# A change to a kernel

A Trainium2 kernel in raw Bass. Each change is traced through the code before it is run; then its result is given, and at the end why.

## The inputs

From the reference program:

~~~python
D_MODEL = 1024
BATCH = 1
SEQ = 256
DEPTH = 2
N_EVEN = (DEPTH + 1) // 2
N_ODD = DEPTH // 2
HEAD_DIM = 64
CONV_W = 3
A_W = D_MODEL // 2
B_W = D_MODEL - A_W
POOL_WINDOWS = (2, 4, 8, 16)
N_POOL = len(POOL_WINDOWS)
POOL_G = B_W // N_POOL
EV_IN_W = 3 * A_W + B_W
MIX_W = A_W + B_W
H_FOX = D_MODEL // (2 * HEAD_DIM)
H_MOBA = D_MODEL // (2 * HEAD_DIM)
H_ATT = H_FOX + H_MOBA
ATT_W = H_ATT * HEAD_DIM
OD_IN_W = 3 * ATT_W + H_FOX
ATTN_SCALE = HEAD_DIM ** -0.5
FOX_Q_BLOCK = 128
MOBA_BLOCK = 256
MOBA_TOPK = 3
MOBA_Q_CHUNK = 32
T5_BUCKETS = 32
T5_MAX_DIST = 128
FORGET_BIAS_INIT = 2.0
D_FF = 2816
RMS_EPS = 1e-6
DEPTH_2 = 1
N_SB_HEADS = 8
N_DIFF_HEADS = 4
N_DIFF_MAPS = 2 * N_DIFF_HEADS
SB_WIDTH = N_SB_HEADS * HEAD_DIM
DIFF_V_DIM = 2 * HEAD_DIM
DIFF_WIDTH = N_DIFF_HEADS * DIFF_V_DIM
DIFF_QK_WIDTH = N_DIFF_MAPS * HEAD_DIM
MIX_WIDTH = SB_WIDTH + DIFF_WIDTH
IN_PROJ_WIDTH = 3 * SB_WIDTH + 2 * DIFF_QK_WIDTH + DIFF_WIDTH
CONV_WIDTH = 3
PLE_DIM = 256
def setup_inputs(seed=0):
    out = dict(first_inputs(seed))
    for name, value in second_inputs(seed + 1).items():
        if name != "x":
            out[name + "_2"] = value
    return out
def setup_inputs(seed=0):
    import zlib
    import numpy as np
    out = dict(_drawn_inputs(seed))
    spreads = {}
    factors = {'ffn_conv_b': 5.917,
     'lambda_q1_2': 6.802,
     'lambda_k1_2': 5.757,
     'lambda_q2_2': 171.904,
     'g_subln_2': 2.678,
     'conv_b_2': 4.535,
     'g_ple_2': 24.791,
     'lambda_k2_2': 64.0}
    for name, (base, spread) in spreads.items():
        noise = np.random.default_rng([zlib.crc32(name.encode()), seed]).standard_normal(out[name].shape)
        drawn = base * np.exp(spread * noise) if base else spread * noise
        out[name] = jnp.asarray(drawn.astype(out[name].dtype))
    for name, factor in factors.items():
        out[name] = (out[name] * factor).astype(out[name].dtype)
    return out
~~~

## The kernel

This version passes the check below. Parts that the changes do not touch are left out, as marked.

~~~python
import math
from contextlib import ExitStack
import concourse.bass as bass
import numpy as np
from concourse import mybir
P = 128
SEQ = 256
D = 1024
DC = D // P
FF = 2816
FC = FF // P
HALF = FC // 2
HD = 64
HEADS = 8
PAIRS = 8
PLE = 256 // P
RING = 4
SLOT = HALF * P
SPAN = 3 * P
TAPS = 3
EPS = 1e-6
NEG = -1e30
BUCKETS = 32
TABLE = 512
ROWS = 2 * HEADS + 1
POOLS = 4
POOL_OUT = 3
WARM_UP = 22
SUBLN_KEEP = 1.0 - (0.8 - 0.6 * math.exp(0.0))
LAMBDA_INIT = 0.8 - 0.6 * math.exp(0.0)
PHASES = [("even_in", 4, DC), ("even_out", 2, DC), ("up0", 11, DC), ("down0", 4, HALF),
          ("qkv0", 6, DC), ("out0", 2, DC), ("up1", 11, DC), ("down1", 4, HALF),
          ("qkv1", 6, DC), ("out1", 2, DC), ("up2", 11, DC), ("down2", 4, HALF),
          ("ple", 2, DC + PLE)]
POOL_SLOTS = {name: (0, 2) for name, _, _ in PHASES} | {"up2": (0, 2, 3)}
VECTORS = [("mix0", DC), ("ffn0", DC), ("mix1", DC), ("ffn1", DC), ("attn2", DC), ("ffn2", DC),
           ("ple", DC), ("final", DC), ("even_taps", TAPS * 4), ("pool_scale", POOLS),
           ("taps0", TAPS * FC), ("bias0", FC), ("taps1", TAPS * FC), ("bias1", FC),
           ("taps2", TAPS * 2 * FC), ("bias2", 2 * FC), ("subln", 1), ("lambdas", 4), ("gate_bias", 1), ("mid", DC)]
MID = 4
COLUMN, VECTOR_COLUMNS = {}, 0
for _name, _n in VECTORS:
    COLUMN[_name] = VECTOR_COLUMNS
    VECTOR_COLUMNS += _n
def build_program(nc, streams, x_in, p_in, vectors_in, pool_in, gate_in, rel_in, onehot_in, count_in, out):
    f32, f32r = mybir.dt.float32, mybir.dt.float32r
    ALU, ACT, AX = mybir.AluOpType, mybir.ActivationFunctionType, mybir.AxisListType
    ds = bass.ds
    base, total = {}, 0
    for name, quads, _ in PHASES:
        base[name] = total
        total += quads
    follow = {PHASES[n][0]: PHASES[n + 1] for n in range(len(PHASES) - 1)}
    quads_of = {name: quads for name, quads, _ in PHASES}
    tiles_of = {name: tiles for name, _, tiles in PHASES}
    ys_base, n = {}, 0
    for name, chunks in (("even_in", 8), ("up0", FC), ("att0", PAIRS), ("up1", FC), ("att1", PAIRS), ("up2", FC)):
        ys_base[name] = n
        n += chunks
# ... lines 60 to 62 left out
    def before(n, *which):
        return sum(k in which for k in kinds[:n])
    def soft_before(n):
        return before(n, "moba", "fox", "diff")
    def stick_before(n):
        return before(n, "stick")
    def ahead(name, i, s):
        if isinstance(i, int) and i == quads_of[name] - 1:
            return (follow[name][0], base[follow[name][0]]) if name in follow else (None, None)
        return name, i + (base[name] + 1)
    EARLY_UNITS = 3
    early_units = [(base[name] + 1, s) for name in ("out0", "out1") for s in range(EARLY_UNITS)]
    def is_early(name, i, s):
        return isinstance(i, int) and (base[name] + i + 1, s) in early_units
    def final_unit(name, i, s):
        return isinstance(i, int) and i == quads_of[name] - 1 and s == RING - 1
    table_dram = nc.dram_tensor("table_dram", (ROWS, TABLE), f32, kind="Internal").ap()
    toeplitz_dram = nc.dram_tensor("toeplitz_dram", (ROWS, P, SEQ), f32, kind="Internal").ap()
    with ExitStack() as ctx:
        def sb(name, shape, dt=f32):
            return ctx.enter_context(nc.sbuf_tensor(name, shape, dt))
        def sem(name):
            return ctx.enter_context(nc.semaphore(name))
# ... lines 86 to 88 left out
        ps = sb("ps", [P, PLE, 2, SEQ], f32r)
        raw = sb("raw", [P, RING, SLOT])
        wh = sb("wh", [P, RING, SLOT], f32r)
        wl = sb("wl", [P, RING, SLOT], f32r)
        qkv = sb("qkv", [P, 3 * DC, SEQ])
        bias = sb("bias", [P, HEADS + 1, SEQ])
# ... lines 95 to 116 left out
        PAD = 16
# ... lines 118 to 124 left out
        def slot(n, a, b):
            return work[:, n, a:b]
        def two(n, width):
            return work[:, n, 0:2 * width].rearrange("p (c t) -> p c t", c=2)
        def halves(n):
            return work[:, n, :].rearrange("p (c t) -> p c t", c=2)
# ... lines 131 to 151 left out
        psum = ctx.enter_context(nc.psum_tensor("psum", [P, 8, 512], f32))
        proj, aux = psum[:, 0:RING, :], psum[:, RING:2 * RING, :]
        QKV_BANKS = 3
# ... lines 155 to 159 left out
        EARLY = QKV_BANKS
        def qkv_bank(u):
            return turned_banks[:, 0, 0:SEQ] if u == EARLY else psum[:, u % QKV_BANKS, 0:SEQ]
# ... lines 163 to 217 left out
        turned_read = sem("turned_read")
        relu_done = sem("relu_done")
        log1p_done = sem("log1p_done")
        soft_done = sem("soft_done")
        stick_done = sem("stick_done")
        diff_copied = sem("diff_copied")
        diff_sum = sem("diff_sum")
        diff_mean = sem("diff_mean")
        diff_guess = sem("diff_guess")
        diff_y = sem("diff_y")
        ple_in = sem("ple_in")
        ple_gate = sem("ple_gate")
        h_final = sem("h_final")
        gained = sem("gained")
        last_scale = sem("last_scale")
        out_ready = sem("out_ready")
        pool_out_ready = sem("pool_out_ready")
        stored = sem("stored")
        flat_ys = ys[:, :, :, :].rearrange("p c a t -> p (c a t)")
        def split_weights(q, s, width):
            if isinstance(q, int) and (q, s) in early_units:
                at = PAIRS * 2 * SEQ + s * 2 * width
                return flat_ys[:, at:at + width], flat_ys[:, at + width:at + 2 * width]
            return wh[:, s, 0:width], wl[:, s, 0:width]
        def unit_bank(name, i, s):
            if name == "out1" and isinstance(i, int) and i == 0 and s == RING - 1:
                return spare_bank
            return proj[:, s:s + 1, 0:SEQ]
        def column(name, m):
            if isinstance(m, int):
                return vec[:, COLUMN[name] + m:COLUMN[name] + m + 1]
            return vec[:, ds(m + COLUMN[name], 1)]
        def each_quad(engine, first, end, body, steps=None, per_quad=0):
            if end - first < 2:
                for i in range(first, end):
                    body(i)
                return
            begun = steps.n if steps else 0
            with engine.Fori(first, end) as i:
                if steps:
                    steps.base, steps.n = (i - first) * per_quad + begun, 0
                body(i)
                if steps:
                    assert steps.n == per_quad, steps.n
# ... lines 262 to 264 left out
            def __init__(self, engine, semaphore):
                self.engine, self.semaphore, self.base, self.n = engine, semaphore, 0, 0
            def mark(self, instruction):
                self.n += 1
                instruction.then_inc(self.semaphore, 1)
                return self.base + self.n
            def wait(self, value):
                self.engine.wait_ge(self.semaphore, value)
            def __call__(self, instruction):
                self.wait(self.mark(instruction))
        block = ctx.enter_context(nc.Block())
        @block.sync
        def _(sp):
            def load_unit(name, i, s):
                tiles = tiles_of[name]
                sp.dma_start(raw[:, s, 0:tiles * P], streams[name][ds(i * RING + s, 1), :, :].rearrange("u p n -> p (u n)"))\
                  .then_inc(raw_landed[s], 16)
            for n in range(4):
                sp.dma_start(h[:, 2 * n:2 * n + 2, :], x_in[:, 2 * n:2 * n + 2, :]).then_inc(x_landed[n], 16)
                if n == 0:
                    sp.dma_start(vec[:, :], vectors_in).then_inc(vectors_landed, 16)
                    load_unit("even_in", 0, 0)
            for s in range(1, RING):
                load_unit("even_in", 0, s)
            for tile, source in ((counts, count_in), (pool_w, pool_in)):
                sp.dma_start(tile, source).then_inc(pool_landed, 16)
            for name, quads, _ in PHASES:
                def load_quad(i):
                    q = i + base[name]
                    for s in range(RING):
                        sp.wait_ge(lo_ready[s], q)
                        load_unit(name, i, s)
                if name == "even_in":
                    load_quad(1)
                    for tile, source in ((p_raw, p_in), (onehot, onehot_in), (rel, rel_in), (gate_w[:, :, :], gate_in)):
                        sp.dma_start(tile, source).then_inc(consts_landed, 16)
                each_quad(sp, 2 if name == "even_in" else 0, quads, load_quad)
            def store(first, end):
                sp.dma_start(out[:, first:end, :], h[:, first:end, :]).then_inc(stored, 16)
# ... lines 304 to 311 left out
        def _(pool):
            steps = Steps(pool, pool_step)
            def split_phase(name, first, end, slots=None):
                tiles = tiles_of[name]
                def split_quad(i):
                    q = i + base[name]
                    for s in slots or POOL_SLOTS[name]:
                        pool.wait_ge(hi_ready, q * RING + s + 1)
                        high, low = split_weights(q, s, tiles * P)
                        nc.gpsimd.tensor_tensor(low, raw[:, s, 0:tiles * P], high.bitcast(f32), ALU.subtract)\
                          .then_inc(lo_ready[s], 1)
# ... lines 323 to 325 left out
                else:
                    each_quad(pool, first, end, split_quad)
            def pick(out_ap, compare, fill, at, pattern, per_row):
                return nc.gpsimd.affine_select(out=out_ap, in_=out_ap, compare_op=compare, fill=fill, base=at, pattern=pattern,
                                               channel_multiplier=per_row)
            split_phase("even_in", 0, 1, slots=(2,))
            nc.gpsimd.memset(neg_ones[:, :], -1.0)
            nc.gpsimd.memset(not_past[:, :], 0.0)
            nc.gpsimd.memset(neg_tri[:, :], -1.0)
            nc.gpsimd.memset(ident[:, :], 0.0)
            steps(nc.gpsimd.memset(sel[:, :, :], 0.0))
            split_phase("even_in", 1, 2)
            pick(ident[:, :], ALU.not_equal, 1.0, 0, [[-1, P]], 1)
            pick(neg_tri[:, :], ALU.is_ge, 0.0, 0, [[-1, P]], 1)
            pick(not_past[:, :], ALU.is_gt, NEG, 0, [[1, P]], -1)
            split_phase("even_in", 2, 3)
            steps(pick(sel[:, :, :], ALU.not_equal, HD ** 0.5, 0, [[-1, HEADS], [0, P]], 1))
            split_phase("even_in", 3, 4)
            pick(sel[:, :, :], ALU.not_equal, HD ** 0.5, -HD, [[-1, HEADS], [0, P]], 1).then_inc(masks_ready, 1)
            for name, quads, _ in PHASES[1:]:
                split_phase(name, 0, quads)
            pool.wait_ge(gained, POOL_OUT)
# ... lines 348 to 351 left out
        def _(act):
            steps = Steps(act, act_step)
            def round_unit(q, s, tiles):
                act.wait_ge(raw_landed[s], (q + 1) * 16)
                if not isinstance(q, int) or q >= 1 and (q, s) not in early_units:
                    act.wait_ge(units_done, q * RING + s - 3)
                nc.scalar.activation(split_weights(q, s, tiles * P)[0], raw[:, s, 0:tiles * P], ACT.Copy).then_inc(hi_ready, 1)
            def round_ahead(name, i, s):
                target, q = ahead(name, i, s)
                if target:
                    round_unit(q, s, tiles_of[target])
            def phase(name, body):
                last = quads_of[name] - 1
                each_quad(act, 0, last, lambda i: body(i))
                body(last)
            def wait_square(n, m):
                act.wait_ge(square_used, m + (DC * n - 1))
            def square_chunk(m, parity):
                nc.scalar.activation(square[:, parity:parity + 1, :], h[:, ds(m, 1), :], ACT.Square).then_inc(square_ready, 1)
            def norm_chunk(n, m, parity):
                wait_square(n, m)
                nc.scalar.activation(xs[:, ds(m, 1), 0, :], h[:, ds(m, 1), :], ACT.Identity,
                                     scale=column(VECTORS[n][0], m)).then_inc(xh_ready, 1)
                if n == MID:
                    nc.scalar.activation(mid_square[:, parity:parity + 1, :], h[:, ds(m, 1), :], ACT.Square, scale=column("mid", m))
                square_chunk(m, parity)
            def norm_root(n):
                if n < 7:
                    nc.scalar.preload_act_table(ACT.Sqrt)
                act.wait_ge(stat_ready, n + 1)
                if n == MID:
                    act.wait_ge(mid_mean, 1)
                    nc.scalar.activation(root, mid_sum, ACT.Sqrt).then_inc(root_ready, 1)
                    nc.scalar.activation(mid_rms, stat, ACT.Sqrt, bias=eps[:, :], scale=1.0 / D).then_inc(mid_root, 1)
                else:
                    nc.scalar.activation(root, stat, ACT.Sqrt, bias=eps[:, :], scale=1.0 / D).then_inc(root_ready, 1)
# ... lines 388 to 399 left out
            def side_input():
                act.wait_ge(consts_landed, 4 * 16)
                nc.scalar.activation(gate_s[:, 0, :, :], gate_w[:, :, :], ACT.Copy)
                nc.scalar.activation(ps[:, :, 0, :], p_raw, ACT.Copy).then_inc(ph_ready, 1)
                act.wait_ge(lam_sum, 1)
                nc.scalar.activation(lam[:, 2:4], aux[:, 1, 0:2], ACT.Exp).then_inc(lam_exp, 1)
            def round_ys(chunk, source, scale=1.0, func=ACT.Copy):
                nc.scalar.activation(ys[:, chunk, 0, :], source, func, scale=scale).then_inc(yh_ready, 1)
            for j in range(quads_of["even_in"]):
                for s in range(RING):
                    round_ahead("even_in", j, s)
                act.wait_ge(pooled, j + 1)
                round_ys(2 * j, aux[:, 0, 0:SEQ], scale=column("pool_scale", j), func=ACT.Identity)
# ... lines 413 to 418 left out
            def residual_out(name, n):
                def body(i):
                    for s in range(RING):
                        final = final_unit(name, i, s)
                        if not final and not is_early(name, i, s):
                            round_ahead(name, i, s)
                        act.wait_ge(bank_read, (i + base[name]) * RING + s + 1)
                        norm_chunk(n, i * RING + s, s % 2)
                        if final:
                            round_ahead(name, i, s)
                phase(name, body)
            def residual_down(name, n):
                def body(i):
                    for s in range(RING):
                        final = final_unit(name, i, s)
                        if not final:
                            round_ahead(name, i, s)
                        if s >= 2:
                            act.wait_ge(bank_read, (i + base[name]) * RING + 2 * (s - 1))
                            norm_chunk(n, i * 2 + (s - 2), s - 2)
                        if final:
                            round_ahead(name, i, s)
                phase(name, body)
            def up(name, layer, func, chunks, both):
                taps, bias_name = f"taps{layer}", f"bias{layer}"
                def last_tap(target, padded, chunk):
                    nc.scalar.activation(target, padded[:, 2:2 + SEQ], ACT.Identity, bias=column(bias_name, chunk),
                                         scale=column(taps, chunk + 2 * chunks)).then_inc(conv_begun, 1)
                def round_product(p, c):
                    act.wait_ge(inner_ready, p + (layer * FC + 1))
                    nc.scalar.activation(ys[:, ds(p, 1), 0, :], up_a[:, c:c + 1, :], ACT.Copy).then_inc(yh_ready, 1)
                def body(i):
                    q = i + base[name]
                    begins = isinstance(i, int) and i == 0
                    for c in range(2):
                        p = i * 2 + c
                        round_ahead(name, i, 2 * c)
                        if begins and c == 0:
                            nc.scalar.preload_act_table(func)
                        act.wait_ge(bank_read, q * RING + 2 * c + 1)
                        last_tap(up_a[:, c, :], up_u[:, c, :], p)
                        if not (begins and c == 0):
                            round_product(p - 1, 1 - c)
                        round_ahead(name, i, 2 * c + 1)
                        act.wait_ge(conv_ready, p + (layer * FC + 1))
                        nc.scalar.activation(up_s[:, c, :], up_a[:, c, :], func).then_inc(gated, 1)
                        if both:
                            act.wait_ge(bank_read, q * RING + 2 * c + 2)
                            last_tap(up_v[:, c, :], up_g[:, c, :], p + FC)
# ... lines 468 to 472 left out
            def attention(layer, name, out_name):
                order = pairs[layer]
                def log1p(n):
                    N = PAIRS * layer + n
                    act.wait_ge(relu_done, stick_before(N) + 1)
                    steps(nc.scalar.activation(stick_l, score_banks[:, :, 0:SPAN], ACT.Abs, scale=HD ** -0.5))
                    steps(nc.scalar.activation(stick_l, stick_l, ACT.Exp, scale=-1.0))
                    nc.scalar.activation(stick_l, stick_l, ACT.Ln, bias=1.0).then_inc(log1p_done, 1)
                def softmax_exp(n):
                    N = PAIRS * layer + n
                    act.wait_ge(logits_done, soft_before(N) + 1)
                    e = scores_sb[n % 2]
                    for half in range(2):
                        for b, (a, z) in enumerate(((0, P), (P, SPAN))):
                            at = 2 * b + half
                            last = nc.scalar.activation(e[:, half, a:z], e[:, half, a:z], ACT.Exp,
                                                        bias=row_max[:, n % 2, at:at + 1],
                                                        accum_out=row_sum[:, n % 2, at:at + 1])
                    last.then_inc(exp_done, 1)
                def copy_turned(n):
                    N = PAIRS * layer + n
# ... lines 494 to 505 left out
                def round_out(n):
                    N = PAIRS * layer + n
                    act.wait_ge(pv_done, N + 1)
                    if order[n][0] != "diff":
                        round_ys(n, out_bank)
                        return
                    if n >= 2:
                        act.wait_ge(ys_ready, ys_base["att1"] + n - 1)
                    nc.scalar.activation(diff_o[n % 2], out_bank, ACT.Copy)
                    nc.scalar.activation(diff_sq, out_bank, ACT.Square).then_inc(diff_copied, 1)
                def diff_root(n):
                    act.wait_ge(diff_mean, n + 1)
                    steps(nc.scalar.activation(diff_r, diff_x, ACT.Ln))
                    nc.scalar.activation(diff_r, diff_r, ACT.Exp, scale=-0.5).then_inc(diff_guess, 1)
                def is_diff(n):
                    return 0 <= n < PAIRS and order[n][0] == "diff"
                def round_next(u):
                    round_ahead(name, u // RING, u % RING)
                def gate_logs():
                    act.wait_ge(fgate_in, 1)
                    steps(nc.scalar.activation(gate_l, gate_z, ACT.Abs))
                    steps(nc.scalar.activation(gate_l, gate_l, ACT.Exp, scale=-1.0))
                    nc.scalar.activation(gate_l, gate_l, ACT.Ln, bias=1.0).then_inc(fgate_log, 1)
                for j in range(PAIRS + 2):
# ... lines 530 to 534 left out
                    if j >= PAIRS:
                        round_out(j - 2)
                    if 0 <= j - 1 < PAIRS and not late:
                        softmax_exp(j - 1)
                    if j < PAIRS:
# ... lines 540 to 557 left out
            def load_bias(layer):
                act.dma_start(bias[:, 0:HEADS, :], toeplitz_dram[layer * HEADS:(layer + 1) * HEADS].rearrange("h p k -> p h k"))\
                   .then_inc(bias_landed, 16)
# ... lines 561 to 582 left out
            norm_root(5)
            up("up2", 2, ACT.Gelu_apprx_tanh, 2 * FC, True)
            residual_down("down2", 6)
            norm_root(6)
            nc.scalar.preload_act_table(ACT.Sigmoid)
            for i in range(quads_of["ple"]):
                for s in range(RING):
# ... lines 590 to 597 left out
                    square_chunk(m, m % 2)
                    nc.scalar.activation(h[:, m, :], h[:, m, :], ACT.Identity, scale=column("final", m)).then_inc(gained, 1)
            norm_root(7)
        @block.vector
        def _(dve):
            steps = Steps(dve, dve_step)
            def split_unit(q, s, tiles):
                dve.wait_ge(hi_ready, q * RING + s + 1)
                high, low = split_weights(q, s, tiles * P)
                nc.vector.tensor_tensor(low, raw[:, s, 0:tiles * P], high.bitcast(f32), ALU.subtract).then_inc(lo_ready[s], 1)
            def split_ahead(name, i, s):
                target, q = ahead(name, i, s)
                if target and s not in POOL_SLOTS[target]:
                    split_unit(q, s, tiles_of[target])
            def phase(name, body, per_quad=0):
                last = quads_of[name] - 1
                each_quad(dve, 0, last, lambda i: body(i), steps, per_quad)
                body(last)
            def norm_low(n, m):
                dve.wait_ge(xh_ready, m + (DC * n + 1))
                nc.vector.scalar_tensor_tensor(xs[:, ds(m, 1), 1, :], h[:, ds(m, 1), :], column(VECTORS[n][0], m),
                                               xs[:, ds(m, 1), 0, :].bitcast(f32), ALU.mult, ALU.subtract).then_inc(xl_ready, 1)
            def add_square(n, m, parity):
                dve.wait_ge(square_ready, m + (DC * n + 1))
                dve.wait_ge(square_used, m + DC * n)
                if n == MID:
                    nc.vector.tensor_tensor(mid_acc[:, :], mid_acc[:, :], mid_square[:, parity, :], ALU.add)
                nc.vector.tensor_tensor(acc[:, :], acc[:, :], square[:, parity, :], ALU.add).then_inc(square_used, 1)
            def norm_scale(n):
                if n == MID:
                    dve.wait_ge(stat_ready, n + 1)
                    steps(nc.vector.tensor_scalar(mid_sum, stat, EPS / D, EPS * EPS, ALU.mult, ALU.add))
                    nc.vector.scalar_tensor_tensor(mid_sum, mid_stat, 1.0 / D, mid_sum, ALU.mult, ALU.add).then_inc(mid_mean, 1)
                dve.wait_ge(root_ready, n + 1)
                steps(nc.vector.reciprocal(rstd[:, :], root))
            def scaled(out_ap, s, q):
                dve.wait_ge(units_done, q * RING + s + 1)
                return nc.vector.tensor_tensor(out_ap, proj[:, s, 0:SEQ], rstd[:, :], ALU.mult)
            def low_ys(chunk, source, name, count):
                dve.wait_ge(yh_ready, count + (ys_base[name] + 1))
                nc.vector.tensor_tensor(ys[:, chunk, 1, :], source, ys[:, chunk, 0, :].bitcast(f32), ALU.subtract)\
                  .then_inc(ys_ready, 1)
            def tap(out_ap, padded, taps, chunk, chunks, k):
                return nc.vector.scalar_tensor_tensor(out_ap, padded[:, k:k + SEQ], column(taps, chunk + k * chunks), out_ap,
                                                      ALU.mult, ALU.add)
# ... lines 643 to 649 left out
            L = COLUMN["lambdas"]
# ... lines 651 to 659 left out
            norm_scale(0)
            for padded, width in ((pool_u, PAD), (pool_a, PAD), (pool_b, PAD), (even_cv, TAPS - 1)):
                last = nc.vector.memset(padded[:, 0:width], 0.0)
            steps(last)
            def small_work():
                A, M = COLUMN["attn2"], COLUMN["mid"]
                nc.vector.tensor_tensor(vec[:, A:A + DC], vec[:, A:A + DC], vec[:, M:M + DC], ALU.mult)
                dve.wait_ge(ph_ready, 1)
                nc.vector.tensor_tensor(gate_s[:, 1, :, :], gate_w[:, :, :], gate_s[:, 0, :, :].bitcast(f32), ALU.subtract)
                nc.vector.tensor_tensor(ps[:, :, 1, :], p_raw, ps[:, :, 0, :].bitcast(f32), ALU.subtract).then_inc(ps_ready, 1)
                dve.wait_ge(table_sum, 1)
                nc.vector.tensor_copy(table, aux[0:ROWS, 2, :]).then_inc(table_ready, 1)
                dve.wait_ge(lam_exp, 1)
                steps(nc.vector.tensor_tensor(lam[:, 4:5], lam[:, 3:4], lam[:, 2:3], ALU.subtract))
                nc.vector.tensor_scalar(lam[:, 5:6], lam[:, 4:5], -LAMBDA_INIT, None, ALU.add)
                nc.vector.tensor_scalar(lam[:, 6:7], column("subln", 0), SUBLN_KEEP, None, ALU.mult)
            for j in range(quads_of["even_in"]):
                scaled(pool_u[:, PAD:PAD + SEQ], 0, j).then_inc(bank_read, 1)
                dve.wait_ge(bank_read, RING * j + 1)
                window, source = 1, pool_u
                for target in (pool_a, pool_b, pool_a, pool_b)[:j + 1]:
                    steps(nc.vector.tensor_tensor(target[:, PAD:PAD + SEQ], source[:, PAD:PAD + SEQ],
                                                  source[:, PAD - window:PAD - window + SEQ], ALU.add))
                    window, source = 2 * window, target
                if j == 0:
                    dve.wait_ge(pool_landed, 2 * 16)
                steps(nc.vector.tensor_tensor(source[:, PAD:2 * PAD], source[:, PAD:2 * PAD], counts[:, j, :], ALU.mult))
                if j >= 1:
                    dve.wait_ge(pooled, j)
                nc.vector.scalar_tensor_tensor(even_p, source[:, PAD:PAD + SEQ], 1.0 / window, pool_u[:, PAD:PAD + SEQ],
                                               ALU.mult, ALU.subtract).then_inc(pooled_in, 1)
                scaled(even_c, 1, j).then_inc(bank_read, 1)
                split_ahead("even_in", j, 1)
                scaled(even_a, 2, j).then_inc(bank_read, 1)
                dve.wait_ge(bank_read, RING * j + 3)
                steps(nc.vector.tensor_tensor(even_cv[:, 2:2 + SEQ], even_c, even_a, ALU.mult))
                steps(nc.vector.tensor_scalar(even_a, even_cv[:, 2:2 + SEQ], column("even_taps", j + 2 * 4), None, ALU.mult))
                steps(tap(even_a, even_cv, "even_taps", j, 4, 1))
                steps(tap(even_a, even_cv, "even_taps", j, 4, 0))
                scaled(even_b, 3, j).then_inc(bank_read, 1)
                dve.wait_ge(bank_read, RING * j + 4)
                nc.vector.tensor_tensor(even_y, even_a, even_b, ALU.mult).then_inc(even_ready, 1)
                if j < quads_of["even_in"] - 1:
                    split_ahead("even_in", j, 3)
                dve.wait_ge(yh_ready, 2 * j + 1)
                nc.vector.scalar_tensor_tensor(ys[:, 2 * j, 1, :], aux[:, 0, 0:SEQ], column("pool_scale", j),
                                               ys[:, 2 * j, 0, :].bitcast(f32), ALU.mult, ALU.subtract).then_inc(ys_ready, 1)
                low_ys(2 * j + 1, even_y, "even_in", 2 * j + 1)
                if j == quads_of["even_in"] - 1:
                    split_ahead("even_in", j, 3)
                if j == 2:
                    small_work()
            def clear_acc():
                steps(nc.vector.memset(acc[:, :], 0.0))
            def residual_out(name, n):
                clear_acc()
                def body(i):
                    q = i + base[name]
                    for s in range(RING):
                        m = i * RING + s
                        dve.wait_ge(units_done, q * RING + s + 1)
                        nc.vector.tensor_tensor(h[:, ds(m, 1), :], h[:, ds(m, 1), :], unit_bank(name, i, s), ALU.add)\
                          .then_inc(bank_read, 1)
                        final = final_unit(name, i, s)
                        if not final and not is_early(name, i, s):
                            split_ahead(name, i, s)
                        dve.wait_ge(bank_read, q * RING + s + 1)
                        norm_low(n, m)
                        add_square(n, m, s % 2)
                        if final:
                            split_ahead(name, i, s)
                phase(name, body)
            def residual_down(name, n):
                clear_acc()
                def body(i):
                    q = i + base[name]
                    split_ahead(name, i, 1)
                    for c in range(2):
                        m = i * 2 + c
                        dve.wait_ge(units_done, q * RING + 3 + c)
                        nc.vector.tensor_tensor(h[:, ds(m, 1), :], h[:, ds(m, 1), :], proj[:, c:c + 1, 0:SEQ], ALU.add)\
                          .then_inc(bank_read, 2)
                        final = final_unit(name, i, 2 + c)
                        if c and not final:
                            split_ahead(name, i, 3)
                        dve.wait_ge(bank_read, q * RING + 2 * c + 2)
                        norm_low(n, m)
                        add_square(n, m, c)
                        if final:
                            split_ahead(name, i, 3)
                phase(name, body)
            def up(name, layer, chunks, both):
                taps, bias_name = f"taps{layer}", f"bias{layer}"
                nc.vector.memset(up_u[:, :, 0:2], 0.0)
                steps(nc.vector.memset(up_g[:, :, 0:2], 0.0))
                def product(p, c, value_unit):
                    dve.wait_ge(gated, p + (layer * FC + 1))
                    if both:
                        dve.wait_ge(value_ready, p + 1)
                    else:
                        dve.wait_ge(bank_read, value_unit)
                    value = up_v[:, c, :] if both else up_g[:, c, 2:2 + SEQ]
                    nc.vector.tensor_tensor(up_a[:, c, :], up_s[:, c, :], value, ALU.mult).then_inc(inner_ready, 1)
                def low_product(p, c):
                    dve.wait_ge(yh_ready, p + (ys_base[name] + 1))
                    nc.vector.tensor_tensor(ys[:, ds(p, 1), 1, :], up_a[:, c:c + 1, :], ys[:, ds(p, 1), 0, :].bitcast(f32),
                                            ALU.subtract).then_inc(ys_ready, 1)
                def body(i):
                    q = i + base[name]
                    begins = isinstance(i, int) and i == 0
                    for c in range(2):
                        p = i * 2 + c
                        begun = (p + layer * FC) * (2 if both else 1) - (layer * FC if both else 0)
                        scaled(up_u[:, c, 2:2 + SEQ], 2 * c, q).then_inc(bank_read, 1)
                        if not (begins and c == 0):
                            product(p - 1, 1 - c, q * RING + 2 * c)
                        dve.wait_ge(conv_begun, begun + 1)
                        steps(tap(up_a[:, c, :], up_u[:, c, :], taps, p, chunks, 1))
                        tap(up_a[:, c, :], up_u[:, c, :], taps, p, chunks, 0).then_inc(conv_ready, 1)
                        split_ahead(name, i, 2 * c)
                        if not (begins and c == 0):
                            low_product(p - 1, 1 - c)
                        scaled(up_g[:, c, 2:2 + SEQ], 2 * c + 1, q).then_inc(bank_read, 1)
                        split_ahead(name, i, 2 * c + 1)
                        if both:
                            dve.wait_ge(conv_begun, begun + 2)
                            steps(tap(up_v[:, c, :], up_g[:, c, :], taps, p + FC, chunks, 1))
                            tap(up_v[:, c, :], up_g[:, c, :], taps, p + FC, chunks, 0).then_inc(value_ready, 1)
# ... lines 788 to 793 left out
            def attention(layer, name, out_name):
                order = pairs[layer]
                def read_out(u):
                    dve.wait_ge(units_done, base[name] * RING + u + 1)
                    nc.vector.tensor_tensor(qkv[:, u, :], qkv_bank(u), rstd[:, :], ALU.mult).then_inc(bank_read, 1)
                def split_next(u):
                    split_ahead(name, u // RING, u % RING)
                def logits(n):
                    N = PAIRS * layer + n
# ... lines 803 to 809 left out
                    S = score_banks
# ... lines 811 to 829 left out
                def normalise(n):
                    N = PAIRS * layer + n
# ... lines 832 to 835 left out
                    if order[n][0] != "diff":
                        for half in range(2):
                            for b, (a, z) in enumerate(spans):
                                at = 2 * b + half
                                last = nc.vector.tensor_scalar(e[:, half, a:z], e[:, half, a:z], inv[:, at:at + 1], None, ALU.mult)
                        last.then_inc(norm_done, 1)
                        return
                    for b in range(2):
                        at = 2 * b + 1
                        last = nc.vector.tensor_scalar(inv[:, at:at + 1], inv[:, at:at + 1], lam[:, 5:6], None, ALU.mult)
                    steps(last)
                    for b, (a, z) in enumerate(spans):
# ... lines 848 to 853 left out
                def relu(n):
                    N = PAIRS * layer + n
                    dve.wait_ge(s_done, N + 1)
                    if n >= 2:
                        dve.wait_ge(t_done, N - 1)
                    nc.vector.tensor_scalar(scores_sb[n % 2], score_banks[:, :, 0:SPAN], 0.0, None, ALU.max).then_inc(relu_done, 1)
                def softplus(n):
                    N = PAIRS * layer + n
                    e = scores_sb[n % 2]
                    dve.wait_ge(log1p_done, stick_before(N) + 1)
                    nc.vector.scalar_tensor_tensor(e, stick_l, HD ** 0.5, e, ALU.mult, ALU.add).then_inc(soft_done, 1)
                def diff_mean_square(n):
                    dve.wait_ge(diff_sum, n + 1)
                    nc.vector.tensor_scalar(diff_x, diff_stat, 1.0 / P, EPS, ALU.mult, ALU.add).then_inc(diff_mean, 1)
                def diff_scale(n):
                    dve.wait_ge(diff_guess, n + 1)
                    steps(nc.vector.tensor_tensor(diff_t, diff_r, diff_r, ALU.mult))
                    steps(nc.vector.scalar_tensor_tensor(diff_t, diff_t, -0.5, diff_x, ALU.mult, ALU.mult))
                    steps(nc.vector.scalar_tensor_tensor(diff_t, diff_t, 1.5, diff_r, ALU.add, ALU.mult))
                    nc.vector.scalar_tensor_tensor(diff_o[n % 2], diff_o[n % 2], lam[:, 6:7], diff_t, ALU.mult, ALU.mult).then_inc(diff_y, 1)
                def is_diff(n):
                    return 0 <= n < PAIRS and order[n][0] == "diff"
                def forget_sums():
                    dve.wait_ge(fgate_log, 1)
                    dve.wait_ge(fgate_in, 1)
                    steps(nc.vector.scalar_tensor_tensor(gate_z, gate_z, 0.0, gate_l, ALU.min, ALU.subtract))
                    steps(nc.vector.tensor_tensor_scan(fcum[0:HEADS, :], neg_fcum[0:HEADS, :], gate_z, 0.0, ALU.add, ALU.add))
                    nc.vector.tensor_scalar(neg_fcum[0:HEADS, :], fcum[0:HEADS, :], -1.0, None, ALU.mult)
                    nc.vector.tensor_scalar(neg_fcum[HD:HD + HEADS, :], fcum[0:HEADS, :], -1.0, None, ALU.mult).then_inc(f_sums, 1)
# ... lines 883 to 887 left out
                for j in range(PAIRS + 2):
                    turn = 0 <= j - 1 < PAIRS
                    late = turn and order[j - 1][0] == "stick"
                    if turn and not late:
                        logits(j - 1)
                    if j < PAIRS:
                        read_out(3 * j)
                    if is_diff(j - 3):
                        diff_scale(j - 3)
                    weighed = 0 <= j - 2 < PAIRS and not is_diff(j - 2)
                    if weighed and j >= PAIRS:
                        low_ys(j - 2, out_bank, f"att{layer}", j - 2)
# ... lines 900 to 924 left out
                    if j == PAIRS:
                        split_ahead(out_name, 0, 1)
                    if layer == 1 and j == 1:
                        dve.wait_ge(mid_root, 1)
# ... lines 929 to 948 left out
            norm_scale(5)
            up("up2", 2, 2 * FC, True)
            residual_down("down2", 6)
            norm_scale(6)
            clear_acc()
            for i in range(quads_of["ple"]):
                q = i + base["ple"]
                for s in range(RING):
                    m = i * RING + s
                    scaled(ple_z[:, m % 2, 0:SEQ], s, q).then_inc(ple_in, 1)
                    split_ahead("ple", i, s)
                    if m:
                        add_square(7, m - 1, (m - 1) % 2)
                    dve.wait_ge(ple_gate, m + 1)
                    nc.vector.tensor_tensor(ple_t[:, m % 2, 0:SEQ], aux[:, s, 0:SEQ], ple_s[:, m % 2, 0:SEQ], ALU.mult)\
                      .then_inc(bank_read, 1)
                    dve.wait_ge(bank_read, q * RING + s + 1)
                    nc.vector.tensor_tensor(h[:, m, :], h[:, m, :], ple_t[:, m % 2, 0:SEQ], ALU.add).then_inc(h_final, 1)
            dve.wait_ge(root_ready, 8)
            nc.vector.reciprocal(rstd[:, :], root).then_inc(last_scale, 1)
            dve.wait_ge(last_scale, 1)
            for m in range(POOL_OUT, DC):
                dve.wait_ge(gained, m + 1)
                nc.vector.tensor_tensor(h[:, m, :], h[:, m, :], rstd[:, :], ALU.mult).then_inc(out_ready, 1)
        @block.tensor
        def _(pe):
            def unit(q, s, bank, inputs, tiles, start=True, stop=True, ready=None, read=None):
                if tiles[0] == 0:
                    pe.wait_ge(lo_ready[s], q + 1)
                    if start and read is not None:
                        pe.wait_ge(bank_read, read)
                high_w, low_w = split_weights(q, s, SLOT if not isinstance(q, int) or (q, s) not in early_units else DC * P)
                for n, t in enumerate(tiles):
                    if ready:
                        ready(t)
                    high, low = inputs(t)
                    first, last = start and n == 0, stop and n == len(tiles) - 1
                    w = slice(t * P, (t + 1) * P)
                    nc.tensor.matmul(bank, high_w[:, w], high, start=first, stop=False)
                    nc.tensor.matmul(bank, high_w[:, w], low, start=False, stop=False)
                    done = nc.tensor.matmul(bank, low_w[:, w], high, start=False, stop=last)
                return done
            ALL = range(DC)
            def slot_read(q, s):
                return None if isinstance(q, int) and q == 0 else q * RING + s - 3
            def begin(q, slots, bank, read, inputs, ready, late=1):
                for s in slots:
                    unit(q, s, bank(s), inputs, range(DC - late), stop=False, ready=ready if s == slots[0] else None, read=read(s))
                for s in slots:
                    unit(q, s, bank(s), inputs, range(DC - late, DC), start=False, ready=ready if s == slots[0] else None)\
                      .then_inc(units_done, 1)
            def slot_bank(s):
                return proj[:, s, 0:SEQ]
            def from_xs(t):
                return xs[:, t, 0, :], xs[:, t, 1, :]
            def from_ys(t):
                return ys[:, t, 0, :], ys[:, t, 1, :]
            def statistics(n):
                pe.wait_ge(square_used, DC * (n + 1))
                last = nc.tensor.matmul(stat, ones[:, :], acc[:, :], start=True, stop=True)
                if n == MID:
                    last = nc.tensor.matmul(mid_stat, ones[:, :], mid_acc[:, :], start=True, stop=True)
                last.then_inc(stat_ready, 1)
            def quad_of(name, inputs):
                def quad(i, slots=range(RING)):
                    q = i + base[name]
                    for s in slots:
                        unit(q, s, slot_bank(s), inputs, ALL, read=slot_read(q, s)).then_inc(units_done, 1)
                return quad
            def from_norm(name, n):
                q, quad = base[name], quad_of(name, from_xs)
                begin(q, (0, 1), slot_bank, lambda s: slot_read(q, s), from_xs, lambda t: pe.wait_ge(xl_ready, DC * n + t + 1))
                statistics(n)
                quad(0, (2, 3))
                each_quad(pe, 1, quads_of[name], quad)
            def out_rest(name):
                each_quad(pe, 1, quads_of[name], quad_of(name, from_ys))
            def down_phase(name, ys_name):
                def quad(i):
                    q = i + base[name]
                    for s in range(RING):
                        b, c = divmod(s, 2)
                        first = isinstance(i, int) and i == 0 and c == 0
                        ready = (lambda t: pe.wait_ge(ys_ready, ys_base[ys_name] + b * HALF + t + 1)) if first else None
                        unit(q, s, slot_bank(c), lambda t: from_ys(b * HALF + t), range(HALF), start=b == 0, stop=b == 1,
                             ready=ready, read=q * RING - 2 + 2 * c).then_inc(units_done, 1)
                quad(0)
                each_quad(pe, 1, quads_of[name], quad)
            def attention(layer, name, out_name, n_norm):
                order = pairs[layer]
                q0 = base[name]
                def qkv_unit(u):
                    read = q0 * RING + (0 if u == EARLY else u - QKV_BANKS + 1)
                    unit(q0 + u // RING, u % RING, qkv_bank(u), from_xs, ALL, read=read).then_inc(units_done, 1)
                def values(n, b, a, z):
                    return qkv[:, 3 * n + 2, b * P + a:b * P + z]
                def scores(n):
                    N = PAIRS * layer + n
# ... lines 1047 to 1076 left out
                def turn(n):
                    N = PAIRS * layer + n
# ... lines 1079 to 1100 left out
                def weigh(n):
                    N = PAIRS * layer + n
# ... lines 1103 to 1123 left out
                def diff_squares(n):
                    pe.wait_ge(diff_copied, n + 1)
                    nc.tensor.matmul(diff_stat, ones[:, :], diff_sq, start=True, stop=True).then_inc(diff_sum, 1)
# ... lines 1127 to 1133 left out
                for j in range(1, PAIRS):
                    late = order[j - 1][0] == "stick"
                    if j == 1:
                        qkv_unit(EARLY)
                    if not late:
                        scores(j - 1)
                    if j > 1:
# ... lines 1141 to 1157 left out
                def out_unit(s, tiles, **flags):
                    ready = (lambda t: pe.wait_ge(ys_ready, ys_base[f"att{layer}"] + t + 1)) if s == 0 else None
                    return unit(out_q, s, unit_bank(out_name, 0, s)[:, 0, :], from_ys, tiles, ready=ready, read=out_q * RING, **flags)
# ... lines 1161 to 1187 left out
            def tables():
                pe.wait_ge(consts_landed, 4 * 16)
                nc.tensor.matmul(aux[0:ROWS, 2, :], rel, onehot, start=True, stop=True).then_inc(table_sum, 1)
                pe.wait_ge(lam_prod, 1)
                nc.tensor.matmul(aux[:, 1, 0:2], ones[:, :], lam[:, 0:2], start=True, stop=True).then_inc(lam_sum, 1)
            def forget_gates():
                pe.wait_ge(ps_ready, 1)
                for t in range(DC):
                    for w, part in ((0, 0), (0, 1), (1, 0)):
                        last = nc.tensor.matmul(gate_bank, gate_s[:, w, t, :], xs[:, t, part, :],
                                                start=t == 0 and w + part == 0, stop=t == DC - 1 and w == 1)
                last.then_inc(fgate_sum, 1)
# ... lines 1200 to 1253 left out
def weight_units(w, order, split=1):
    tiles = w.reshape(-1, P, w.shape[1] // P, P).transpose(2, 1, 0, 3)[order]
    m, _, k, _ = tiles.shape
    return np.ascontiguousarray(tiles.reshape(m, P, split, k // split, P).transpose(0, 2, 1, 3, 4)).reshape(m * split, P, -1)
def channel_columns(v):
    return np.ascontiguousarray(v.reshape(-1, P).T)
def distance_bucket():
    dist = (SEQ - 1 - np.arange(TABLE)).astype(np.int64)
    exact = BUCKETS // 2
    far = np.maximum(dist, 1).astype(np.float32)
    log_b = exact + (np.log(far / np.float32(exact)) / np.float32(math.log(128 / exact)) * (BUCKETS - exact)).astype(np.int64)
    bucket = np.where(dist < exact, np.maximum(dist, 0), np.minimum(log_b, BUCKETS - 1))
    rows = np.zeros((BUCKETS + 1, TABLE), np.float32)
    rows[bucket, np.arange(TABLE)] = 1.0
    rows[BUCKETS, dist < 0] = NEG
    return rows
def kernel(**inputs):
# ... lines 1271 to 1319 left out
    aps = {name: nc.dram_tensor(f"in_{name}", v.shape, mybir.dt.float32, kind="ExternalInput").ap() for name, v in arrays.items()}
    out = nc.dram_tensor("out_0", (P, DC, SEQ), mybir.dt.float32, kind="ExternalOutput").ap()
# ... lines 1322 to 1328 left out
~~~

## The check

Each version is built for the chip and then run in the instruction-level simulator with its race detector on. The run must end, and the outputs must be finite and agree with the reference within bounds. A version can fail by a data race, a semaphore race, a deadlock, NaN or inf, wrong values, a read of memory that it has not written, or a refusal by the build. The simulator fills memory that was never written with NaN and refuses most reads of bytes that still belong to an earlier tile.

## Change 1, to the kernel above

~~~diff
--- before.py
+++ after.py
@@ -32,7 +32,7 @@
           ("qkv0", 6, DC), ("out0", 2, DC), ("up1", 11, DC), ("down1", 4, HALF),
           ("qkv1", 6, DC), ("out1", 2, DC), ("up2", 11, DC), ("down2", 4, HALF),
           ("ple", 2, DC + PLE)]
-POOL_SLOTS = {name: (0, 2) for name, _, _ in PHASES} | {"up2": (0, 2, 3)}
+POOL_SLOTS = {name: () for name, _, _ in PHASES}
 VECTORS = [("mix0", DC), ("ffn0", DC), ("mix1", DC), ("ffn1", DC), ("attn2", DC), ("ffn2", DC),
            ("ple", DC), ("final", DC), ("even_taps", TAPS * 4), ("pool_scale", POOLS),
            ("taps0", TAPS * FC), ("bias0", FC), ("taps1", TAPS * FC), ("bias1", FC),
@@ -236,8 +236,8 @@
         flat_ys = ys[:, :, :, :].rearrange("p c a t -> p (c a t)")
         def split_weights(q, s, width):
             if isinstance(q, int) and (q, s) in early_units:
-                at = PAIRS * 2 * SEQ + s * 2 * width
-                return flat_ys[:, at:at + width], flat_ys[:, at + width:at + 2 * width]
+                at = PAIRS * 2 * SEQ + s * 2 * DC * P
+                return flat_ys[:, at:at + DC * P], flat_ys[:, at + DC * P:at + 2 * DC * P]
             return wh[:, s, 0:width], wl[:, s, 0:width]
         def unit_bank(name, i, s):
             if name == "out1" and isinstance(i, int) and i == 0 and s == RING - 1:
@@ -688,9 +688,11 @@
                     dve.wait_ge(pooled, j)
                 nc.vector.scalar_tensor_tensor(even_p, source[:, PAD:PAD + SEQ], 1.0 / window, pool_u[:, PAD:PAD + SEQ],
                                                ALU.mult, ALU.subtract).then_inc(pooled_in, 1)
+                split_ahead("even_in", j, 0)
                 scaled(even_c, 1, j).then_inc(bank_read, 1)
                 split_ahead("even_in", j, 1)
                 scaled(even_a, 2, j).then_inc(bank_read, 1)
+                split_ahead("even_in", j, 2)
                 dve.wait_ge(bank_read, RING * j + 3)
                 steps(nc.vector.tensor_tensor(even_cv[:, 2:2 + SEQ], even_c, even_a, ALU.mult))
                 steps(nc.vector.tensor_scalar(even_a, even_cv[:, 2:2 + SEQ], column("even_taps", j + 2 * 4), None, ALU.mult))
@@ -733,6 +735,7 @@
                 clear_acc()
                 def body(i):
                     q = i + base[name]
+                    split_ahead(name, i, 0)
                     split_ahead(name, i, 1)
                     for c in range(2):
                         m = i * 2 + c
@@ -740,8 +743,8 @@
                         nc.vector.tensor_tensor(h[:, ds(m, 1), :], h[:, ds(m, 1), :], proj[:, c:c + 1, 0:SEQ], ALU.add)\
                           .then_inc(bank_read, 2)
                         final = final_unit(name, i, 2 + c)
-                        if c and not final:
-                            split_ahead(name, i, 3)
+                        if not final:
+                            split_ahead(name, i, 2 + c)
                         dve.wait_ge(bank_read, q * RING + 2 * c + 2)
                         norm_low(n, m)
                         add_square(n, m, c)
@@ -977,7 +980,7 @@
                     pe.wait_ge(lo_ready[s], q + 1)
                     if start and read is not None:
                         pe.wait_ge(bank_read, read)
-                high_w, low_w = split_weights(q, s, SLOT if not isinstance(q, int) or (q, s) not in early_units else DC * P)
+                high_w, low_w = split_weights(q, s, SLOT)
                 for n, t in enumerate(tiles):
                     if ready:
                         ready(t)
~~~

### Trace

1. The hunks in order.
   - `POOL_SLOTS` becomes `()` for every phase. This touches the Pool's `split_quad` loop, the filter in `split_ahead`, and the producer of `lo_ready[0]`, `lo_ready[2]` and, for up2, `lo_ready[3]`.
   - `split_weights` uses the constant `DC * P` for early units, in `flat_ys`.
   - The even_in loop on Vector gains `split_ahead` for slots 0 and 2.
   - `residual_down` gains slot 0 at the head of its body, and `2 + c` replaces 3.
   - The PE's `unit` passes `SLOT` as width.

2. Does the address arithmetic of early units move? Early units belong to out0 and out1, whose tiles are DC = 8, so width was 1024 before and is 1024 now. For s=0, `at` is 8*2*256 = 4096. For s=2 the last byte range ends at 4096 + 2*2048 + 2048 = 10240 elements, below FC*512 = 11264. On the PE, non-early units already passed `SLOT` = 1408, and a slice `w` of an 8-tile unit ends at 1024. Nothing changes in the bytes touched.

3. What does the Pool still do? `split_phase("even_in", 0, 1, slots=(2,))` is an explicit tuple, so `slots or POOL_SLOTS[name]` gives (2,) and slot 2 of quad 0 is split there. Later calls pass no slots and get `()`, so nothing is waited for or incremented. Slots 0, 1 and 3 of quad 0 are split in left-out lines, presumably on Vector; the explicit (2,) differed from the old (0, 2), so that code probably does not depend on the table. Lines 323 to 325 of `split_phase` are left out, so how an empty loop body is emitted is not shown in full.

4. Is lo_ready[2] safe with two producers? Pool raises it to 1 for q=0. Vector's next increment, q=1, follows `dve.wait_ge(hi_ready, 7)`. ACT's seventh increment follows `act.wait_ge(units_done, 1*4+2-3)` = 3, and the PE's third unit followed `pe.wait_ge(lo_ready[2], 1)`. The chain orders both increments and the two writes of `wl` slot 2.

5. even_in, trips j=0, 2, 3. The new slot 0 split at j waits hi_ready 4(j+1)+1. At j=0 this is 5; ACT issues `round_ahead` for all four slots before `act.wait_ge(pooled, j + 1)`, and the slot 0 one waits units_done 1, already met by `scaled(pool_u..., 0, j)`. Slot 2 at j=0 waits hi_ready 7, which needs units_done 3, the value `scaled(even_a, 2, j)` has just waited for. At j=3 `ahead` gives even_out quad 0 with q=4, same arithmetic. Each slot 0, 1, 2, 3 is called once per trip: slot 3 before `low_ys` for j<3 and after it for j=3. No wait circle appears here.

6. residual_down, trip i=0 of down0, then i=3. Head of body: slots 0 and 1 wait on roundings that ACT performs at s=0 and s=1 with no preceding wait on Vector's work of this trip. At c=0, the add raises bank_read by 2, then slot 2 is split; ACT rounds s=2 before its `act.wait_ge(bank_read, ...)`, so hi_ready arrives. At c=1, slot 3's rounding comes after `norm_chunk` of the first chunk, whose bank_read condition Vector met at c=0 and whose square_used condition was met before this trip. At i=3, `final_unit` is true only for s=3, so slot 2 is split in place and slot 3 after `add_square`. Every slot once. The additions hold.

7. `residual_out`, `up` and `ple` call `split_ahead` for every slot of the trip. In `up` the calls are `2 * c` and `2 * c + 1`, thus 0, 1, 2, 3; the matching roundings come before ACT's waits on later Vector work, such as `conv_ready`. up2's slots 0, 2, 3 are also requested by the calls in down1, attention and up2 itself, as far as printed.

8. `residual_out` has an exception: `if not final and not is_early(name, i, s)`. For name out0, i=0 and s=0, 1, 2, `(base["out0"] + 1, s)` is in `early_units`, so Vector skips three splits there. Who makes them? base["out0"] = 4+2+11+4+6 = 27, so the early quad is q=28. Before the change, Pool split (28, 0) and (28, 2) through its table, and Vector split (28, 1) in `attention`.

9. In Vector's `attention`, the printed call is
   `if j == PAIRS: split_ahead(out_name, 0, 1)`.
   It covers slot 1 alone. `split_next(u)` goes through `name`, that is qkv0, with u at most 23: its last quad reaches `ahead` = out0 quad 0, q=27, never q=28. So only calls with `out_name` can produce (28, 0) and (28, 2). The diff adds none in `attention`. Lines 900 to 924 and 929 to 948 are left out; no such call is visible, and the printed form names one slot, fitting the old table in which 1 was Vector's only early slot.

10. Consequence with real numbers. After q=27, lo_ready[0] is 28. The PE's `out_rest("out0")` calls quad 1 as an integer, and `unit` executes `pe.wait_ge(lo_ready[s], q + 1)` = 29 on slot 0. Pool runs an empty body for out0; Vector's `residual_out` skips slot 0. The value stays 28. units_done stops short of 28*4+1 = 113, so Vector's last `residual_out` trip stops at `dve.wait_ge(units_done, q * RING + s + 1)`. SP's load of up1 quad 0 slot 0 waits `lo_ready[0] >= 29` as well, and ACT's rounding ahead waits for that load. All engines stop.

11. Could anything hang earlier? The split of qkv0 quads inside `attention` depends on left-out calls of `split_next`. If only odd slots were called, lo_ready[0] would stall already at qkv0 quad 1, also a hang. If all are called, step 10 stands.

12. Weighing. No unordered access turned up in the printed additions; the `wl` writes remain behind hi_ready. The fault met first on the printed lines is a missing producer of lo_ready[0] and lo_ready[2] for the early quad of out0, certain on every schedule unless a left-out line of `attention` calls `split_ahead(out_name, 0, 0)` and slot 2. The forecast is that the run stops with the PE waiting on lo_ready[0].

Verdict before the run: it deadlocks (chance of passing: 30 in 100).

### Result

The version deadlocked.

~~~text
DeadlockException: Deadlock detected!
simulate(): machine quiescent with 7 timeline(s) still parked — deadlock:
  Core 0: DVE waits for PE, PE waits for DVE.
  The program has branches, so an instruction said to be still to come may never run.
  Core 0: DVE is stuck at I-3197 (TensorTensor, kernel.py:723): units_done (Sem116) is 112 and must be >= 113. PE I-6660 (Matmult, kernel.py:992) would add 1, but comes 24 instructions after I-6636, where PE is stuck; 75 more instructions would add to it.
  Core 0: PE is stuck at I-6636 (EventSemaphore, just before kernel.py:990): lo_ready0 (Sem112) is 28 and must be >= 29. DVE I-3199 (TensorTensor, kernel.py:607) would add 1, but comes 1 instruction after I-3197, where DVE is stuck; 18 more instructions would add to it.
  Core 0: PL is stuck at I-710 (EventSemaphore, just before kernel.py:350): gained (Sem176) is 0 and must be >= 3. ACT I-2198 (Activation, kernel.py:599) would add 1, but comes 409 instructions after I-1327, where ACT is stuck; 7 more instructions would add to it.
  Core 0: ACT is stuck at I-1327 (EventSemaphore, just before kernel.py:358): raw_landed0 (Sem100) is 464 and must be >= 480. SP I-333 (DMACopy, kernel.py:280) would add 16, but comes 1 instruction after I-9208, where SP is stuck; 6 more instructions would add to it.
  Core 0: SP is stuck at I-9208 (FusedRegOps, just before kernel.py:280): lo_ready0 (Sem112) is 28 and must be >= 29. DVE I-3199 (TensorTensor, kernel.py:607) would add 1, but comes 1 instruction after I-3197, where DVE is stuck; 18 more instructions would add to it.
~~~

## Trying a fix

Steps 8 to 10 found it: emptying `POOL_SLOTS` leaves early slots 0 and 2 without a split. PE needs `lo_ready0` 29 but finds 28; DVE needs `units_done` 113 but finds 112. Splitting both in `residual_out` follows the early roundings; out1 is covered too.

~~~diff
--- before.py
+++ after.py
@@ -724,5 +724,5 @@
                           .then_inc(bank_read, 1)
                         final = final_unit(name, i, s)
-                        if not final and not is_early(name, i, s):
+                        if not final and (s != 1 or not is_early(name, i, s)):
                             split_ahead(name, i, s)
                         dve.wait_ge(bank_read, q * RING + s + 1)
~~~

Vector now raises `lo_ready[0]` and `lo_ready[2]` for quad 28, and for out1's early quad, while draining quad 0, which needs no split of quad 1. Slot 1 keeps its single split in `attention`. ACT likely rounds all three early units before its own `residual_out`, so `hi_ready` arrives. The main risk is a second deadlock in the left-out order of layer 1's attention or of ple; the printed arithmetic favours passing. Chance of passing: 83 in 100.

The patched version passed the check.

The run confirms that the early quads of out0 and out1 both get their low parts (the patched version was not run on a chip). The patch cures the fault. Slots 0 and 2 are now split while quad 0 is drained, later in Vector's order than slot 1, which keeps its call in `attention`. That they follow ACT's early roundings rests on left-out lines. Another place for slot 0, not tried, is beside `split_ahead(out_name, 0, 1)`, whose wait on `hi_ready` already covers slot 0's rounding.

## Why change 1 failed

Every unit that PE awaits needs exactly one producer of its low part and its `lo_ready` increment. `POOL_SLOTS` decided both sides: the Pool loops over it, and `split_ahead` filters by it. `is_early` makes Vector's `residual_out` skip slots 0, 1 and 2 of the early quads. With `(0, 2)` the Pool covered slots 0 and 2, and `attention` covers slot 1; with `()` nothing covered slot 0, nor, as far as printed, slot 2. By the code's own waits, and the Trainium skill's Debugging Trainium Hangs on unsatisfiable semaphore waits, a chip would hang too (not run).

The trace in hindsight. The forecast was right; steps 8 to 10 decided it.

Step 7 is false twice. "`residual_out`, `up` and `ple` call `split_ahead` for every slot": `residual_out` omits early slots, as step 8 corrects. Up2's slots "requested by the calls in down1, attention and up2 itself": up2 quad 0 is requested by out1's last quad, because `follow` puts up2 after out1, and only the later quads by up2 itself; down1's last quad requests qkv1 and the calls in `attention` reach no further than out1.

Step 3 guessed at quad 0's producers, and steps 9 and 11 leaned on left-out lines of `attention`. The first result settles slot 0: its count got past qkv0, so neither earlier stall happened, and no unseen call supplied q = 28. That slot 2 lacked its split too remains likely, since the stop came at slot 0 and the patched version supplied both together.

To carry over. When a table that assigns work to an engine is emptied, list every unit the other engine deliberately skips, here those under `is_early`, and find a new producer for each increment before trusting the calls added elsewhere.
